# A change to a kernel

A Trainium2 kernel in raw Bass. Each change is traced through the code before it is run; then its result is given, and at the end why.

## The inputs

From the reference program:

~~~python
D_MODEL = 1024
BATCH = 1
SEQ = 256
DEPTH = 2
ROPE_THETA = 500000.0
NORM_EPS = 1e-6
LN_EPS = 1e-5
Q_BLOCK = 128
N_EVEN = (DEPTH + 1) // 2
N_ODD = DEPTH // 2
A_WIDTH = D_MODEL // 2
A_QK_DIM = 64
A_HEADS = A_WIDTH // (2 * A_QK_DIM)
A_V_DIM = 2 * A_QK_DIM
A_ROT = A_QK_DIM // 4
B_WIDTH = D_MODEL // 2
B_GROUPS = 4
B_GROUP_CH = B_WIDTH // B_GROUPS
B_CHUNK = 128
EVEN_IN = 3 * A_WIDTH + 2 * B_WIDTH
C_WIDTH = D_MODEL // 2
C_WINDOWS = (2, 4, 8, 16)
C_GROUPS = len(C_WINDOWS)
C_GROUP_CH = C_WIDTH // C_GROUPS
D_HEADS = 8
D_NOPE = 64
D_ROPE = 32
D_V = 64
D_Q_RANK = 384
D_KV_RANK = 256
D_WIDTH = D_HEADS * D_V
ODD_IN = C_WIDTH + D_Q_RANK + D_KV_RANK + D_ROPE
FFN_DENSE = 2816
N_EXPERTS = 8
TOP_K = 2
FFN_EXPERT = 3584
kernel_name = "hybrid_diffattn_sgu_pool_mla_moe"
~~~

The reference program's inputs, by name, type and shape:

~~~text
x: float32 [1, 256, 1024]
norm_mix_even: float32 [1, 1024]
w_in_even: float32 [1, 1024, 2560]
lam_q1: float32 [1, 64]
lam_k1: float32 [1, 64]
lam_q2: float32 [1, 64]
lam_k2: float32 [1, 64]
subln_g: float32 [1, 128]
sgu_ln_g: float32 [1, 512]
sgu_ln_b: float32 [1, 512]
sgu_w: float32 [1, 4, 128, 128]
sgu_b: float32 [1, 4, 128]
w_out_even: float32 [1, 1024, 1024]
norm_ffn_even: float32 [1, 1024]
ffn_wg: float32 [1, 1024, 2816]
ffn_wu: float32 [1, 1024, 2816]
ffn_wd: float32 [1, 2816, 1024]
norm_mix_odd: float32 [1, 1024]
w_in_odd: float32 [1, 1024, 1184]
pool_w: float32 [1, 4, 128, 128]
pool_scale: float32 [1, 512]
q_norm_g: float32 [1, 384]
w_uq: float32 [1, 384, 768]
kv_norm_g: float32 [1, 256]
w_ukv: float32 [1, 256, 1024]
w_out_odd: float32 [1, 1024, 1024]
norm_ffn_odd: float32 [1, 1024]
router: float32 [1, 1024, 8]
moe_wg: float32 [1, 8, 1024, 3584]
moe_wu: float32 [1, 8, 1024, 3584]
moe_wd: float32 [1, 8, 3584, 1024]
final_norm: float32 [1024]
~~~

## The kernel

This version passes the check below. Parts that the changes do not touch are left out, as marked.

~~~python
import math
from contextlib import ExitStack
import numpy as np
import concourse.bass as bass
from concourse import mybir
F32 = mybir.dt.float32
F32R = mybir.dt.float32r
I32 = mybir.dt.int32
ALU = mybir.AluOpType
ACT = mybir.ActivationFunctionType
AX = mybir.AxisListType
P = 128
D = 1024
S = 256
T = S // P
KC = D // P
NORM_EPS = 1e-6
# ... lines 18 to 25 left out
NE, FE = 8, 3584
FB = FE // 512
SLOTS = P
EXTRA = 2 * S // (SLOTS + 1)
# ... lines 30 to 45 left out
        both = np.stack([np.cos(ang), np.sin(ang)])
# ... lines 47 to 70 left out
def trunk(nc, A, consts_d, bands_d, out):
    units, groups = [], {}
    def add(name, src, shape, quantum):
# ... lines 74 to 116 left out
    Q1 = units[-1].first + units[-1].quanta
    quanta = [(u, k) for u, unit in enumerate(units) for k in range(unit.quanta)]
    RING1, RING2, NQ = 4, 7, 4
# ... lines 120 to 146 left out
    with ExitStack() as ctx:
        def sbuf(name, shape, dt=F32, on=ctx):
            return on.enter_context(nc.sbuf_tensor(name, [P] + list(shape), dt))
        def sem(name):
            return ctx.enter_context(nc.semaphore(name))
# ... lines 152 to 159 left out
        active = ctx.enter_context(nc.sbuf_tensor("active", [1, ITEMS + 1], I32))
        expert = ctx.enter_context(nc.sbuf_tensor("expert", [1, ITEMS], I32))
        xn = sbuf("xn", [T, D])
# ... lines 163 to 166 left out
        tokens = sbuf("tokens", [T, D])
        xg_rows = sbuf("xg_rows", [D])
        y_hi = sbuf("y_hi", [D], F32R)
        gain = sbuf("gain", [D])
# ... lines 171 to 203 left out
        e2 = sbuf("e2", [MAPS, S], on=odd)
# ... lines 205 to 209 left out
        c_hi = sbuf("c_hi", [5, S], F32R, on=odd)
        c_lo = sbuf("c_lo", [5, S], F32R, on=odd)
        odd.close()
        route = ExitStack()
        xT = sbuf("xT", [KC, S], on=route)
# ... lines 215 to 230 left out
        hT_hi = sbuf("hT_hi", [2, 4, P], F32R)
        hT_lo = sbuf("hT_lo", [2, 4, P], F32R)
        y_lo = sbuf("y_lo", [D], F32R)
        pick = sbuf("pick", [T, SLOTS])
        pickT = sbuf("pickT", [S], F32R)
        ring_b = sbuf("ring_b", [RING2 - RING1, 4096])
        g_act = xn[:, 0, 0:512]
        g_mul = xn[:, 0, 512:1024]
        y_kept = xn[:, 1, :]
        e_first = xn[:, 0, :].rearrange("p (m k) -> p m k", m=MAPS)
        kf = xn[:, :, 0:768].rearrange("p t (m d) -> p t m d", m=MAPS)
        bands = eT2[:, :, :, :].rearrange("p t m q -> p (t m q)")[:, 0:4 * 384].rearrange("p (g s) -> p g s", g=4)
        pooledT = qf[:, :, :, :].rearrange("p t m d -> p (t m d)")[:, 0:4 * S].rearrange("p (g s) -> p g s", g=4)
        qf_junk = qf[:, :, :, :].rearrange("p t m d -> p t (m d)")
        ps = ctx.enter_context(nc.psum_tensor("ps", [P, 8, 512], F32))
        flat = ps[:, :, :].rearrange("p b n -> p (b n)")
        xs = nc.dram_tensor("xs", (ITEMS + 1, P, D), F32, kind="Internal").ap()
        def st(name, k=0, n=None):
            at, w = dict(SSQ=(0, 8), MS=(8, 8), ROOT=(16, 8), NEGMAX=(24, 8), ESUM=(32, 8), MAX=(40, 8), EINV=(48, 8),
                         SUM=(56, 2), NEGMU=(58, 2), VSQ=(60, 2), LDOT=(62, 2), LEXP=(64, 2), NLAM=(66, 1), TMP=(67, 1),
                         JUNK=(68, 1), MARK=(69, 1), LEFT=(70, 1), NEGMAX1=(72, 8), ESUM1=(80, 8),
                         EINV1=(88, 8), RSTD=(96, 2), LNBIAS=(98, 2), RSTDQK=(100, 4),
                         SUBC=(104, 1), TABLE=(105, 1))[name]
            return stats[:, at + k:at + k + (w if n is None else n)]
# ... lines 255 to 257 left out
        ident = con("ident")
        def slot(s):
            return ring_a[:, s] if s < RING1 else ring_b[:, s - RING1]
        ident_in, const_in, x_in, lead_gain_in, grow_in, gain_in, even_in, bands_in, odd_in, rw_in = map(sem, (
            "ident_in", "const_in", "x_in", "lead_gain_in", "grow_in", "gain_in", "even_in", "bands_in", "odd_in", "rw_in"))
        loaded = [sem(f"loaded{s}") for s in range(RING2)]
        first_in = [sem(f"first_in{k}") for k in range(units[0].quanta - 1)]
        hi_done, lo_done, q_used = sem("hi_done"), sem("lo_done"), sem("q_used")
        t_ready = [sem("t_ready0"), sem("t_ready1")]
        t_free = [sem("t_free0"), sem("t_free1")]
        t_head, evacuated, kv_first = map(sem, ("t_head", "evacuated", "kv_first"))
        lead_gain_turned, lead_gain_done, gains_turned, gains_done = map(sem, (
            "lead_gain_turned", "lead_gain_done", "gains_turned", "gains_done"))
        ssq_done, ms_done, root_done, rstd_done = map(sem, ("ssq_done", "ms_done", "root_done", "rstd_done"))
        dve_chain = sem("dve_chain")
        lam_dot, lam_exp, roped = sem("lam_dot"), sem("lam_exp"), sem("roped")
        mu_done, vsq_done, ln_ready, ln_step, ln_applied = map(sem, (
            "mu_done", "vsq_done", "ln_ready", "ln_step", "ln_applied"))
        sgu_masked, ob_done, oa_done, od_done = map(sem, ("sgu_masked", "ob_done", "oa_done", "od_done"))
        scored, sc_read, negmax, exped, combined, o_ready = map(sem, (
            "scored", "sc_read", "negmax", "exped", "combined", "o_ready"))
        diag_done, row_done, fgate = sem("diag_done"), sem("row_done"), sem("fgate")
        fsilu, fmul, f_head, f_done, down_added = map(sem, ("fsilu", "fmul", "f_head", "f_done", "down_added"))
        kpe_done = sem("kpe_done")
        h_done = sem("h_done")
        logits_done, top_done, top_exp, sel_done, routed = map(sem, (
            "logits_done", "top_done", "top_exp", "sel_done", "routed"))
        rwg_done = sem("rwg_done")
        xn_done = sem("xn_done")
        zeroed, xs_cleared, rows_done, xs_in, xg_loaded = map(sem, (
            "zeroed", "xs_cleared", "rows_done", "xs_in", "xg_loaded"))
        y_out, y_stored, kept_in, kept_added = map(sem, ("y_out", "y_stored", "kept_in", "kept_added"))
        picked, gathered, pickT_ready, pickT_done, xg_head, xg_rest = map(sem, (
            "picked", "gathered", "pickT_ready", "pickT_done", "xg_head", "xg_rest"))
        silu_done, mul_done, hT_ready, hT_head, hT_rest = map(sem, (
# ... lines 293 to 300 stand in the diff
        def emptied(k):
            return t_free[k % 2], k // 2 + 1
        def fbank(k):
            return k % 2 if fills["mix_odd"] <= k < fills["mix_odd"] + 4 else 6 + k % 2
        EV = dict(q=1, k=2, vb=3, ub=4, v=5, cq=6, ckv=7, uq0=8, uq1=9, ukv0=10, ukv1=11, pool=12)
        @block.sync
        def _(sp):
# ... lines 308 to 330 left out
            def load(j, i, ex, wait=True):
                kind, f = ORDER[j]
                if wait:
                    sp.wait_ge(lo_done, Q1 + QI * i + 4 * (j - RING2 + 1))
# ... lines 335 to 367 left out
            extra_count = sp.value_load(active[0:1, 0:1], min_val=0, max_val=EXTRA)
            with sp.Fori(NE, ITEMS) as i:
                with sp.If(extra_count + NE - i > 0):
# ... lines 371 to 374 left out
            for t in range(T):
                sp.wait_ge((out_ready, out_ready1)[t], 1)
                sp.dma_start(out[0].rearrange("(t p) d -> p t d", p=P)[:, t], xn[:, t, :]).then_inc(stored, 16)
            sp.wait_ge(stored, 16 * T)
        @block.gpsimd
        def _(pool):
            def gains(*parts):
                at = 0
                for v, w in parts:
                    pool.dma_start(gain[:, at:at + w], v.partition_broadcast(P)).then_inc(gain_in, 16)
# ... lines 385 to 396 left out
            pool.wait_ge(gain_in, 16 * 2)
            pool.wait_ge(ln_ready, 1)
            for t in range(T):
                vg = proj[:, t, 2048:2560]
                pool.tensor_scalar(vg, vg, st("ROOT", t, 1), st("LNBIAS", t, 1), ALU.mult, ALU.add).then_inc(ln_step, 1)
                pool.wait_ge(ln_step, 2 * t + 1)
                pool.tensor_tensor(vg, vg, gain[:, 0:512], ALU.mult).then_inc(ln_step, 1)
                pool.wait_ge(ln_step, 2 * t + 2)
                pool.tensor_tensor(vg, vg, gain[:, 512:1024], ALU.add).then_inc(ln_applied, 1)
            pool.wait_ge(ln_applied, 2)
            gains((A["norm_ffn_odd"][0], D))
# ... lines 408 to 414 left out
            pool.dma_start(xs.rearrange("n p d -> p n d"), zeros[:, :].rearrange("p (u d) -> p u d", u=1).to_broadcast(
                [P, ITEMS + 1, D])).then_inc(xs_cleared, 16)
            pool.wait_ge(xn_done, T)
            gains((A["final_norm"], D))
            pool.wait_ge(xs_cleared, 16)
            pool.wait_ge(rows_done, 1)
            for t in range(T):
                for n in range(2):
                    pool.indirect_dma_start(xs.rearrange("n p d -> (n p) d"),
                                            bass.IndirectOffsetOnAxis(row_of[:, t, n:n + 1], 0), tokens[:, t, :],
                                            None).then_inc(xs_in, 16)
            pool.wait_ge(xs_in, 16 * 2 * T)
            pool.wait_ge(gathered, 1)
            pool.wait_ge(y_stored, 16 * (NE - 1) + 1)
            for n in range(2):
                if n:
                    pool.wait_ge(kept_added, T)
# ... lines 432 to 437 stand in the diff
            heads_made = [0]
            copy = nc.scalar.activation
            for name in GCOLS:
                a = GCOLS[name]
                k = {"q_norm_g": 3, "kv_norm_g": 2, "subln_g": 1}.get(name, KC)
                act.dma_start(grow[a:a + k, :], A[name][0].rearrange("(c p) -> c p", p=P)).then_inc(
                    lead_gain_in if name == "norm_mix_even" else grow_in, 16)
            def hi_upto(n):
                while split[0] < min(n, Q1):
# ... lines 447 to 453 left out
                    if q >= NQ:
                        act.wait_ge(q_used, q - NQ + 1)
                    copy(w_hi[:, q % NQ, 0:w], slot(u % RING1)[:, k * w:(k + 1) * w], ACT.Copy).then_inc(hi_done, 1)
                    split[0] += 1
            def norm_sums(srcs, junk):
                for c, src in enumerate(srcs):
                    copy(junk[c], src, ACT.Square, accum_out=st("SSQ", c, 1)).then_inc(ssq_done, 1)
            def half_sums(half, tiles=range(T), junk=xn):
                for t in tiles:
                    cols = slice(512 * half, 512 * half + 512)
                    copy(junk[:, t, cols], h[:, t, cols], ACT.Square,
                         accum_out=st("SSQ", 2 * half + t, 1)).then_inc(ssq_done, 1)
            def root(n, w, at=0):
                act.wait_ge(ms_done, n)
                copy(st("ROOT", at, w), st("MS", at, w), ACT.Sqrt).then_inc(root_done, 1)
            def head(name, f, dst, chunks=2, base=0, g=None, each=None):
                k = fills[name] + f
                act.wait_ge(*filled(k))
                src = ps[:, fbank(k), 0:256 * chunks].rearrange("p (c s) -> p c s", c=chunks)
                c0 = base + 2 * f
                if g is None:
                    ins = copy(dst[:, c0:c0 + chunks, :], src, ACT.Copy, scale=1.0 if each is None else each)
                else:
                    for c in range(chunks):
                        at = GCOLS[g] + 2 * f + c
                        ins = copy(dst[:, c0 + c, :], src[:, c, :], ACT.Copy, scale=gcol[:, at:at + 1])
                ins.then_inc(t_head, 1)
            def head_tile(name, t, each=1.0):
                k = fills[name] + t
                act.wait_ge(*filled(k))
                copy(xt_hi[:, 4:8, P * t:P * (t + 1)], ps[:, 6 + k % 2, :].rearrange("p (c s) -> p c s", c=4), ACT.Copy,
                     scale=each).then_inc(t_head, 1)
            def evac(k, dst, src):
                act.wait_ge(*filled(k))
                copy(dst, src, ACT.Copy).then_inc(t_free[k % 2], 1)
# ... lines 489 to 492 left out
            def exponentials(L, ee, qt, maps):
# ... lines 494 to 496 left out
                for m in maps:
                    ins = copy(mine[:, m, 0:w], mine[:, m, 0:w], ACT.Exp, bias=st(neg, m, 1), accum_out=st(total, m, 1))
                return ins
            act.wait_ge(ident_in, 16)
            copy(st("TABLE"), ident[:, 0:1], ACT.Copy)
# ... lines 502 to 506 left out
            norm_sums([h[:, t, :] for t in range(T)], [xn[:, t, :] for t in range(T)])
# ... lines 508 to 511 left out
            for t in range(T):
                ins = copy(proj[:, t, 0:512], ps[:, t, :], ACT.Copy, scale=st("RSTD", t, 1))
# ... lines 514 to 519 left out
            for t in range(T):
                ins = copy(proj[:, t, 512:1024], ps[:, 2 + t, :], ACT.Copy, scale=st("RSTD", t, 1))
# ... lines 522 to 528 left out
            for t in range(T):
                ins = copy(proj[:, t, 2048:2560], ps[:, t, :], ACT.Gelu_apprx_tanh, scale=st("RSTD", t, 1),
                           accum_out=st("SUM", t, 1))
            ins.then_inc(evacuated, 1)
            act.wait_ge(mu_done, 1)
            for t in range(T):
                copy(e[:, 2 * t:2 * t + 2, :], proj[:, t, 2048:2560].rearrange("p (a s) -> p a s", a=2),
                     ACT.Square, bias=st("NEGMU", t, 1), accum_out=st("VSQ", t, 1)).then_inc(vsq_done, 1)
# ... lines 537 to 540 left out
            copy(st("LEXP"), st("LDOT"), ACT.Exp).then_inc(lam_exp, 1)
# ... lines 542 to 588 left out
            for f, w in enumerate(widths):
# ... lines 590 to 594 left out
                copy(x, x, ACT.Silu).then_inc(fsilu, 1)
# ... lines 596 to 599 left out
                copy(f_hi[:, f % 2, 0:c, :], x, ACT.Copy).then_inc(f_head, 1)
# ... lines 601 to 630 left out
            for t in range(T):
                copy(qf_junk[:, t, 0:CKV], proj2[:, t, 896:896 + CKV], ACT.Square,
                     accum_out=st("SSQ", 2 + t, 1)).then_inc(ssq_done, 1)
# ... lines 634 to 640 left out
            for t in range(T):
                copy(qf[:, t, :, :].rearrange("p m d -> p (m d)"), flat[:, 1024 * t:1024 * t + 768], ACT.Copy,
                     scale=st("RSTDQK", t, 1)).then_inc(evacuated, 1)
            hi_upto(first("ukv") + 4)
            for t in range(T):
                act.wait_ge(*((kv_first, 1) if t == 0 else (q_used, end("ukv"))))
                src = flat[:, 2048 * (1 - t):2048 * (1 - t) + 1024].rearrange("p (m d) -> p m d", m=MAPS)
                copy(kf[:, t, :, 0:D_NOPE], src[:, :, 0:D_NOPE], ACT.Copy, scale=st("RSTDQK", 2 + t, 1))
                copy(kv[:, t, :, D_NOPE:2 * D_NOPE], src[:, :, D_NOPE:2 * D_NOPE], ACT.Copy,
# ... lines 650 to 662 left out
            for t in range(T):
                ins = copy(proj2[:, t, 0:512], ps[:, 2 + t, :], ACT.Copy, scale=st("RSTD", t, 1))
# ... lines 665 to 670 left out
            for f in range(4):
# ... lines 672 to 675 left out
                copy(xt_hi[:, f, :], ps[:, 6 + k % 2, 0:256], ACT.Copy, scale=pool_s[:, f:f + 1]).then_inc(t_head, 1)
# ... lines 677 to 690 left out
            half_sums(0)
            hi_upto(Q1)
            evac(fills["router"], xT[:, 0:2, :], ps[:, 6 + fills["router"] % 2, :].rearrange("p (c s) -> p c s", c=2))
            act.wait_ge(h_done, 4)
            half_sums(1, (0,))
            k = fills["router"] + 2
            evac(k, xT[:, 4:6, :], ps[:, 6 + k % 2, :].rearrange("p (c s) -> p c s", c=2))
            half_sums(1, (1,))
            root(8, 2)
            act.wait_ge(top_done, 1)
            copy(wts[:, :, 1:2], wts[:, :, 0:1], ACT.Exp).then_inc(top_exp, 1)
            assert split[0] == Q1
            def expert_head(i, q):
# ... lines 704 to 707 left out
                act.wait_ge(q_used, Q1 + QI * i + q - NQ + 1)
                nc.scalar.activation(w_hi[:, (Q1 + q) % NQ, 0:1024], slot(j % RING2)[:, 1024 * k:1024 * k + 1024],
                                     ACT.Copy).then_inc(hi_done, 1)
            def gathered_heads(n):
                act.wait_ge(gathered, n + 1)
                nc.scalar.activation(xg_hi[:, :, :], ps[:, 0:2, :].rearrange("p b (c s) -> p (b c) s", s=P),
                                     ACT.Copy).then_inc(xg_head, 1)
            def y_rows(i, half):
                if half == 0:
                    act.wait_ge(y_stored, 16 * i + 1)
                    act.wait_ge(q_used, Q1 + QI * (i + 1))
# ... lines 719 to 731 stand in the diff
                    while done[0] < n:
                        expert_head(i, done[0])
                        done[0] += 1
                def heads_ahead(unit):
                    heads_upto(min(4 * (pos_of[unit] + 1) + NQ - 1, QI))
                def hT_heads(f):
                    act.wait_ge(hT_ready, FB * i + f + 1)
                    nc.scalar.activation(hT_hi[:, f % 2], ps[:, 7, :].rearrange("p (c s) -> p c s", c=4),
                                         ACT.Copy).then_inc(hT_head, 1)
                for f in range(FB):
# ... lines 742 to 755 stand in the diff
                if not by_product:
                    gathered_heads(i + 1)
                if not by_product:
                    heads_upto(QI + NQ)
                    y_rows(i, 0)
                    heads_upto(QI + NQ + 1)
                    y_rows(i, 1)
                    heads_upto(QI + AHEAD)
            for q in range(NQ - 1):
                expert_head(0, q)
            gathered_heads(0)
            copy(st("MARK"), ident[:, 0:1], ACT.Copy).then_inc(y_out, 1)
            copy(st("LEFT"), ident[:, 0:1], ACT.Copy).then_inc(y_stored, 1)
            for q in range(NQ - 1, AHEAD):
# ... lines 770 to 773 left out
            act.wait_ge(routed, 1)
            extra_count = act.value_load(active[0:1, 0:1], min_val=0, max_val=EXTRA)
            with act.Fori(NE, ITEMS) as i:
                with act.If(extra_count + NE - i > 0):
                    y_heads(i - 1)
                    gathered_heads(i)
# ... lines 780 to 791 stand in the diff
            chain = [0]
            split = [0]
            v = nc.vector
            def link(ins):
                chain[0] += 1
                ins.then_inc(dve_chain, 1)
                dve.wait_ge(dve_chain, chain[0])
            def lo_upto(n):
                while split[0] < min(n, Q1):
# ... lines 801 to 804 left out
                    v.tensor_tensor(w_lo[:, q % NQ, 0:w], slot(u % RING1)[:, k * w:(k + 1) * w],
                                    w_hi[:, q % NQ, 0:w].bitcast(F32), ALU.subtract).then_inc(lo_done, 1)
                    split[0] += 1
            ssq = [0]
            roots = [0]
            heads_seen = [0]
            def mean_eps(w, width, eps=NORM_EPS, src="SSQ"):
                v.tensor_scalar(st("MS", 0, w), st(src, 0, w), 1.0 / width, eps, ALU.mult, ALU.add).then_inc(ms_done, 1)
# ... lines 813 to 816 left out
            def rstd(halves=True):
                ssq[0] += 4 if halves else 2
                dve.wait_ge(ssq_done, ssq[0])
                if halves:
                    link(v.tensor_tensor(st("SSQ", 0, 2), st("SSQ", 0, 2), st("SSQ", 2, 2), ALU.add))
                mean_eps(2, D)
# ... lines 823 to 825 left out
            def rest(name, f, dst, chunks=2, base=0, g=None, each=None):
# ... lines 827 to 829 left out
                src = ps[:, fbank(k), 0:256 * chunks].rearrange("p (c s) -> p c s", c=chunks)
                hi, lo = (d[:, base + 2 * f:base + 2 * f + chunks, :] for d in dst)
                if g is not None:
                    for c in range(chunks):
# ... lines 834 to 854 left out
            def rope(x, tab, half, G, tmp):
# ... lines 856 to 864 left out
                return v.tensor_tensor(x2, tmp[2], tmp[3], ALU.add)
# ... lines 866 to 877 left out
            def scores0(L, scale, bank):
                dve.wait_ge(scored, 3 * L + 1)
                v.scalar_tensor_tensor(out=e_first, in0=ps[:, bank:bank + 2, :].rearrange("p b (m k) -> p (b m) k", k=P),
                                       scalar=scale, in1=causal, op0=ALU.mult, op1=ALU.add).then_inc(sc_read, 1)
# ... lines 882 to 884 left out
            def scores1(L, ee, scale, bank, half):
# ... lines 886 to 889 left out
                v.scalar_tensor_tensor(out=mine[:, :, P:S], in0=sc[:, :, P:S], scalar=scale, in1=causal[:, 0:4, :],
                                       op0=ALU.mult, op1=ALU.add).then_inc(sc_read, 1)
# ... lines 892 to 990 left out
            def subnorm(qt):
# ... lines 992 to 997 left out
                v.tensor_scalar(st("MS", 4 * qt, 4), st("SSQ", 4 * qt, 4), 1.0 / P, NORM_EPS, ALU.mult,
                                ALU.add).then_inc(ms_done, 1)
# ... lines 1000 to 1031 left out
            v.tensor_copy(rrow[:, :], ps[:, 6 + k % 2, 0:S]).then_inc(t_free[k % 2], 1)
            row = rrow[:, :].rearrange("p (u s) -> p u s", u=1)
            for f, w in enumerate(widths):
# ... lines 1035 to 1042 left out
                v.tensor_tensor(x, ps[:, a:a + c, 0:256], row.to_broadcast([P, c, S]), ALU.mult).then_inc(fgate, 1)
# ... lines 1044 to 1068 left out
            dve.wait_ge(ssq_done, ssq[0])
            v.tensor_scalar(st("MS", 0, 2), st("SSQ", 0, 2), 1.0 / CQ, NORM_EPS, ALU.mult, ALU.add)
            v.tensor_scalar(st("MS", 2, 2), st("SSQ", 2, 2), 1.0 / CKV, NORM_EPS, ALU.mult, ALU.add).then_inc(ms_done, 1)
# ... lines 1072 to 1139 left out
            dve.wait_ge(gain_in, 16 * 3)
            for half in range(2):
                cols = slice(512 * half, 512 * half + 512)
# ... lines 1143 to 1166 left out
            for half in range(2):
                cols = slice(512 * half, 512 * half + 512)
                ins = v.scalar_tensor_tensor(out=tokens[:, 1, cols], in0=h[:, 1, cols], scalar=st("RSTD", 1, 1),
                                             in1=gain[:, cols], op0=ALU.mult, op1=ALU.mult)
# ... lines 1171 to 1176 left out
            link(v.tensor_scalar(place[:, :, :], ps[:, 6 + k % 2, 0:T * NE].rearrange("p (t n) -> p t n", t=T), 1.0, None,
                                 ALU.add))
            link(v.tensor_tensor(place[:, :, :], place[:, :, :], sel[:, :, :], ALU.mult))
            link(v.tensor_scalar(slot_of[:, :, 0:NE], place[:, :, :], -1.0, None, ALU.add))
            def gates():
                dve.wait_ge(top_exp, 1)
                link(v.tensor_scalar(wts[:, :, 2:3], wts[:, :, 1:2], 1.0, None, ALU.add))
# ... lines 1184 to 1189 left out
                link(v.tensor_tensor(gate[:, :, :], gate[:, :, :], gtmp[:, :, :], ALU.add))
                v.tensor_copy(gate_of[:, :, 0:NE], gate[:, :, :])
            def extras():
# ... lines 1193 to 1195 left out
                link(v.reduce_sum(over[:, 1, :], cmp1[:, 0], AX.X))
                v.tensor_scalar(place[:, :, :], slot_of[:, :, 0:NE], -float(SLOTS), None, ALU.add)
# ... lines 1198 to 1202 left out
                v.reduce_sum(over[:, 3, 0:EXTRA], one, AX.X)
                which = con("iota8").rearrange("p (u b) -> p u b", u=1).to_broadcast([P, EXTRA, NE])
                link(v.tensor_tensor(cmp2[:, 1, 0:EXTRA, :], one, which, ALU.mult))
                v.reduce_sum(over[0:1, 0, 0:1], over[0:1, 3, 0:EXTRA], AX.X)
                link(v.reduce_sum(over[:, 2, 0:EXTRA], cmp2[:, 1, 0:EXTRA, :], AX.X))
                v.tensor_copy(active[0:1, 0:1], over[0:1, 0, 0:1])
                v.tensor_copy(expert[0:1, NE:ITEMS], over[0:1, 2, 0:EXTRA])
                for src, dst in ((place, slot_of), (gate, gate_of)):
# ... lines 1211 to 1214 left out
                    link(v.reduce_sum(dst[:, :, NE:ITEMS], cmp1[:, :, 0:EXTRA, :], AX.X))
                v.memset(st("JUNK"), 0.0).then_inc(routed, 1)
                dve.wait_ge(routed, 1)
            def token_rows():
# ... lines 1219 to 1223 left out
                v.scalar_tensor_tensor(out=rows[:, :, :], in0=nth, scalar=float(SLOTS), in1=slots, op0=ALU.mult, op1=ALU.add)
                used = over[:, 3, 0:EXTRA].rearrange("p (u n) -> p u n", u=1).to_broadcast([P, T, EXTRA])
                link(v.tensor_tensor(valid[:, :, NE:ITEMS], valid[:, :, NE:ITEMS], used, ALU.mult))
                link(v.scalar_tensor_tensor(out=rows[:, :, :], in0=rows[:, :, :], scalar=1.0, in1=valid[:, :, :], op0=ALU.add,
                                            op1=ALU.mult))
                for t in range(T):
                    v.reduce_sum(row_f[:, t, 0:1], rows[:, t, :], AX.X)
                    ins = v.reduce_max(row_f[:, t, 1:2], rows[:, t, :], AX.X)
                link(ins)
                link(v.tensor_tensor(row_f[:, :, 0:1], row_f[:, :, 0:1], row_f[:, :, 1:2], ALU.subtract))
                v.tensor_scalar(row_of[:, :, :], row_f[:, :, :], -1.0, None, ALU.add).then_inc(rows_done, 1)
            def kept_gates():
                kept = NE - 1
                for n in range(2):
# ... lines 1238 to 1240 left out
                    link(v.reduce_sum(gate_kept[:, :, n:n + 1], valid[:, :, 0:kept], AX.X))
            def expert_rest(i, q):
                j, k = q // 4, q % 4
                dve.wait_ge(hi_done, Q1 + QI * i + q + 1)
                v.tensor_tensor(w_lo[:, (Q1 + q) % NQ, 0:1024], slot(j % RING2)[:, 1024 * k:1024 * k + 1024],
                                w_hi[:, (Q1 + q) % NQ, 0:1024].bitcast(F32), ALU.subtract).then_inc(lo_done, 1)
            def choose(n):
                for t in range(T):
                    ins = v.tensor_scalar(pick[:, t, :], con("iota"), slot_of[:, t, bass.ds(n, 1)], None, ALU.is_equal)
                ins.then_inc(picked, 1)
            def gathered_rests(n):
                dve.wait_ge(xg_head, n + 1)
                v.tensor_tensor(xg_lo[:, :, :], ps[:, 0:2, :].rearrange("p b (c s) -> p (b c) s", s=P),
                                xg_hi[:, :, :].bitcast(F32), ALU.subtract).then_inc(xg_rest, 1)
            def kept_rows(n, t):
                dve.wait_ge(kept_in, 16 * T * (n + 1))
                if n:
# ... lines 1258 to 1279 stand in the diff
                    while done[0] < n:
                        expert_rest(i, done[0])
                        done[0] += 1
                def rests_ahead(unit):
                    rests_upto(min(4 * (pos_of[unit] + 1) + NQ - 1, QI))
                def hT_rests(f):
                    dve.wait_ge(hT_head, FB * i + f + 1)
                    v.tensor_tensor(hT_lo[:, f % 2], ps[:, 7, :].rearrange("p (c s) -> p c s", c=4),
                                    hT_hi[:, f % 2].bitcast(F32), ALU.subtract).then_inc(hT_rest, 1)
                for f in range(FB):
# ... lines 1290 to 1293 left out
                    dve.wait_ge(silu_done, FB * i + f + 1)
                    if f:
                        dve.wait_ge(hT_ready, FB * i + f)
                    v.tensor_tensor(g_mul, g_act, ps[:, 2 * (f % 2) + 1, :], ALU.mult).then_inc(mul_done, 1)
                    if by_product and f == 0:
# ... lines 1299 to 1302 left out
                hT_rests(FB - 1)
                if not by_product:
# ... lines 1305 to 1310 left out
            for q in range(NQ - 1):
# ... lines 1312 to 1314 left out
            expert_rest(0, NQ - 1)
            extras()
            token_rows()
            for q in range(NQ, AHEAD):
                expert_rest(0, q)
            kept_gates()
            with dve.Fori(0, NE - 1) as i:
                item_rests(i, AHEAD, False)
            item_rests(NE - 1, AHEAD, True, kept=True)
# ... lines 1324 to 1348 stand in the diff
        def _(pe):
            def bank_free(k):
                if k >= 2:
                    pe.wait_ge(*emptied(k - 2))
            def three(out_, a_hi, a_lo, q, c0, c1, first, last):
                pe.matmul(out_, a_hi, w_hi[:, q, c0:c1], start=first, stop=False)
                pe.matmul(out_, a_hi, w_lo[:, q, c0:c1], start=False, stop=False)
                return pe.matmul(out_, a_lo, w_hi[:, q, c0:c1], start=False, stop=last)
            def turn(name, f, src, chunks=2):
                k = fills[name] + f
                bank_free(k)
                for c in range(chunks):
                    for t in range(T):
                        ins = pe.transpose(ps[:, fbank(k), 256 * c + P * t:256 * c + P * (t + 1)], src(2 * f + c, t), ident)
                ins.then_inc(t_ready[k % 2], 1)
            def keep_pace(n, bank, w):
                for _ in range(n):
                    pe.matmul(ps[:, bank, 0:w], ident, table[:, 0:w], start=True, stop=True)
            def h_chunk(c, t):
                return h[:, t, P * c:P * (c + 1)]
            def turn_qk(name, f, w, src):
                k = fills[name] + f
                bank_free(k)
                for mm in range(2):
                    for t in range(T):
                        ins = pe.transpose(ps[0:w, 6 + k % 2, 256 * mm + P * t:256 * mm + P * (t + 1)],
                                           src(2 * (f % 4) + mm, t), ident)
                ins.then_inc(t_ready[k % 2], 1)
            def turn_probs(name, f, src):
                k = fills[name] + f
                bank_free(k)
                for m in range(4):
                    ins = pe.transpose(ps[:, 6 + k % 2, P * m:P * (m + 1)], src(m), ident)
                ins.then_inc(t_ready[k % 2], 1)
            def projection(q, kq, w, banks, tiles=range(T)):
                for t in tiles:
                    for c in range(2):
                        kc = 2 * kq + c
                        ins = three(ps[:, banks[t], 0:w], xt_hi[:, kc, P * t:P * (t + 1)], xt_lo[:, kc, P * t:P * (t + 1)],
                                    q % NQ, c * w, (c + 1) * w, kc == 0, kc == KC - 1)
# ... lines 1389 to 1394 left out
            def scores_second(qt_, kt_, w, bank, half):
                for m in range(4):
                    ins = pe.matmul(ps[:, bank + m // 2, S * (m % 2):S * (m % 2 + 1)], qt_[0:w, 4 * half + m, P:S],
                                    kt_[0:w, 4 * half + m, 0:S], start=True, stop=True)
                ins.then_inc(scored, 1)
            def mix_rows(q, c, a_hi, a_lo, banks, first):
                for t in range(T):
                    for half in range(2):
                        ins = three(ps[:, banks[t] + half, :], a_hi[:, c, P * t:P * (t + 1)], a_lo[:, c, P * t:P * (t + 1)],
                                    q % NQ, 512 * half, 512 * half + 512, first, False)
                ins.then_inc(q_used, 1)
            def attention_tile(q, kq, half, banks, t):
                for c in range(2):
                    kc = 4 + 2 * kq + c
                    ins = three(ps[:, banks[t] + half, :], xt_hi[:, kc, P * t:P * (t + 1)],
                                xt_lo[:, kc, P * t:P * (t + 1)], q % NQ, 512 * c, 512 * c + 512, False, kc == KC - 1)
# ... lines 1411 to 1426 left out
            def turn_tile(name, t, src):
                k = fills[name] + t
                bank_free(k)
                for c in range(4):
                    ins = pe.transpose(ps[:, 6 + k % 2, P * c:P * (c + 1)], src(c), ident)
# ... lines 1432 to 1434 left out
            pe.transpose(ps[:, 5, 0:KC], grow[0:KC, :], ident[0:KC, 0:KC]).then_inc(lead_gain_turned, 1)
# ... lines 1436 to 1443 left out
            for kq in range(4):
# ... lines 1445 to 1448 left out
                if kq == 0:
                    pe.wait_ge(grow_in, 16 * 6)
                    pe.transpose(ps[:, 4, 0:NG], grow[0:NG, :], ident[0:NG, 0:NG]).then_inc(gains_turned, 1)
# ... lines 1452 to 1787 left out
            def gather(n, moved):
                if moved:
                    pe.wait_ge(xg_loaded, 16 * n)
                else:
                    pe.wait_ge(picked, 1)
                for c in range(KC):
                    o = ps[:, c // 4, P * (c % 4):P * (c % 4 + 1)]
                    if moved:
                        ins = pe.transpose(o, xg_rows[:, P * c:P * (c + 1)], ident)
                    else:
                        for t in range(T):
                            ins = pe.matmul(o, tokens[:, t, P * c:P * (c + 1)], pick[:, t, :], start=(t == 0),
                                            stop=(t == T - 1))
                ins.then_inc(gathered, 1)
            def gate_up(i, part, quanta_of, first, f):
                for kq in quanta_of:
                    q = 4 * first + kq
                    pe.wait_ge(lo_done, Q1 + QI * i + q + 1)
                    for c in range(2):
                        kc = 2 * kq + c
                        ins = three(ps[:, 2 * (f % 2) + part, :], xg_hi[:, kc, :], xg_lo[:, kc, :], (Q1 + q) % NQ,
# ... lines 1809 to 1814 stand in the diff
                        pe.wait_ge(hT_rest, FB * i + f)
                    for c in range(4):
                        ins = pe.transpose(ps[:, 7, P * c:P * (c + 1)], g_mul[:, P * c:P * (c + 1)], ident)
                    ins.then_inc(hT_ready, 1)
                def down(f, chunks=range(4)):
                    pe.wait_ge(hT_rest, FB * i + f + 1)
# ... lines 1821 to 1829 stand in the diff
                for f in range(FB):
                    if f >= 2:
                        pe.wait_ge(mul_done, FB * i + f - 1)
# ... lines 1833 to 1850 stand in the diff
                    gather(i + 1, True)
# ... lines 1852 to 1882 stand in the diff
                item(i, False)
            item(NE - 1, True)
            pe.wait_ge(routed, 1)
# ... lines 1886 to 1893 stand in the diff
       "pool_w", "pool_scale", "q_norm_g", "w_uq", "kv_norm_g", "w_ukv", "w_out_odd", "norm_ffn_odd", "router",
       "moe_wg", "moe_wu", "moe_wd", "final_norm"]
def kernel(**inputs):
    import numpy as np
    import concourse.bacc as bacc
    from concourse.bass_utils import run_bass_kernel_spmd as run
# ... lines 1900 to 1904 left out
    out = nc.dram_tensor("out_0", (1, S, D), F32, kind="ExternalOutput").ap()
# ... lines 1906 to 1908 left out
~~~

## The check

Each version is built for the chip and then run in the instruction-level simulator with its race detector on. The run must end, and the outputs must be finite and agree with the reference within bounds. A version can fail by a data race, a semaphore race, a deadlock, NaN or inf, wrong values, a read of memory that it has not written, or a refusal by the build. The simulator fills memory that was never written with NaN and refuses most reads of bytes that still belong to an earlier tile.

## Change 1, to the kernel above

~~~diff
--- before.py
+++ after.py
@@ -293,8 +293,13 @@
             "silu_done", "mul_done", "hT_ready", "hT_head", "hT_rest"))
         y_head, y_rest, scattered, added, last_added = map(sem, (
             "y_head", "y_rest", "scattered", "added", "last_added"))
-        y_half, scale_ready, out_ready, out_ready1, stored = map(sem, (
-            "y_half", "scale_ready", "out_ready", "out_ready1", "stored"))
+        y_piece, scale_ready, out_ready, out_ready1, stored = map(sem, (
+            "y_piece", "scale_ready", "out_ready", "out_ready1", "stored"))
+        gain_applied = sem("gain_applied")
+        piece_cols = (slice(0, 512), slice(512, 768), slice(768, 1024))
+        piece_of_y = (ps[:, 4, :], ps[:, 5, 0:256], ps[:, 6, 0:256])
+        piece_rows = ((ps[:, 2, :], ps[:, 4, :]), (ps[:, 3, 0:256], ps[:, 5, 0:256]), (ps[:, 0, 0:256], ps[:, 6, 0:256]))
+        PIECES = len(piece_cols)
         block = ctx.enter_context(nc.Block())
         def filled(k):
             return t_ready[k % 2], k // 2 + 1
@@ -432,6 +437,11 @@
                 for t in range(T):
                     pool.indirect_dma_start(tokens[:, t, :], None, xs.rearrange("n p d -> (n p) d"),
                                             bass.IndirectOffsetOnAxis(row_of[:, t, n:n + 1], 0)).then_inc(kept_in, 16)
+            pool.wait_ge(gain_in, 16 * 4)
+            for n in range(2):
+                pool.wait_ge(last_added, T * (n + 1))
+                pool.tensor_tensor(xn[:, 1, piece_cols[n]], h[:, 1, piece_cols[n]], gain[:, piece_cols[n]],
+                                   ALU.mult).then_inc(gain_applied, 1)
         @block.scalar
         def _(act):
             split = [0]
@@ -719,13 +729,12 @@
                 nc.scalar.activation(y_kept[:, 512 * half:512 * half + 512], ps[:, 4 + half, :],
                                      ACT.Copy).then_inc(y_out, 1)
             def y_heads(i):
-                for half in range(2):
-                    if half == 0:
-                        act.wait_ge(y_half, i - NE + 2)
+                for n in range(PIECES):
+                    if n < PIECES - 1:
+                        act.wait_ge(y_piece, (PIECES - 1) * (i - NE + 1) + n + 1)
                     else:
                         act.wait_ge(q_used, Q1 + QI * (i + 1))
-                    nc.scalar.activation(y_hi[:, 512 * half:512 * half + 512], ps[:, 4 + half, :],
-                                         ACT.Copy).then_inc(y_head, 1)
+                    nc.scalar.activation(y_hi[:, piece_cols[n]], piece_of_y[n], ACT.Copy).then_inc(y_head, 1)
             def item_heads(i, start, by_product):
                 done = [start]
                 def heads_upto(n):
@@ -742,14 +751,14 @@
                     if f:
                         heads_ahead(("gate", f))
                         hT_heads(f - 1)
+                    if by_product and f == 1:
+                        act.wait_ge(pickT_ready, i - NE + 2)
+                        nc.scalar.activation(pickT[:, :], ps[:, 6, 0:S], ACT.Copy).then_inc(pickT_done, 1)
                     heads_ahead(("up", f))
                     act.wait_ge(q_used, Q1 + QI * i + 4 * (pos_of[("up", f)] + 1))
                     if f:
                         act.wait_ge(mul_done, FB * i + f)
                     nc.scalar.activation(g_act, ps[:, 2 * (f % 2), :], ACT.Silu).then_inc(silu_done, 1)
-                    if by_product and f == 3:
-                        act.wait_ge(pickT_ready, i - NE + 2)
-                        nc.scalar.activation(pickT[:, :], ps[:, 6, 0:S], ACT.Copy).then_inc(pickT_done, 1)
                 heads_upto(QI - 3)
                 hT_heads(FB - 1)
                 heads_upto(QI)
@@ -780,12 +789,14 @@
                     item_heads(i, 0, True)
             copy(st("TABLE"), ident[:, 0:1], ACT.Sqrt)
             y_heads(extra_count + NE - 1)
-            for half in range(2):
+            for n in range(PIECES):
                 for t in range(T):
-                    act.wait_ge(last_added, T * half + t + 1)
-                    half_sums(half, (t,), tokens)
+                    act.wait_ge(last_added, T * n + t + 1)
+                    copy(tokens[:, t, piece_cols[n]], h[:, t, piece_cols[n]], ACT.Square,
+                         accum_out=st("SSQ", T * n + t, 1)).then_inc(ssq_done, 1)
             root(9, 2)
-            act.wait_ge(scale_ready, 3)
+            act.wait_ge(scale_ready, 2)
+            act.wait_ge(gain_applied, 2)
             copy(xn[:, 1, :], xn[:, 1, :], ACT.Copy, scale=st("ROOT", 1, 1)).then_inc(out_ready1, 1)
         @block.vector
         def _(dve):
@@ -1258,22 +1269,25 @@
                     dve.wait_ge(kept_added, T)
                 v.scalar_tensor_tensor(out=h[:, t, :], in0=tokens[:, t, :], scalar=gate_kept[:, t, n:n + 1], in1=h[:, t, :],
                                        op0=ALU.mult, op1=ALU.add).then_inc(kept_added, 1)
-            def y_rests(n, half):
-                dve.wait_ge(y_head, 2 * n + half + 1)
-                v.tensor_tensor(y_lo[:, 512 * half:512 * half + 512], ps[:, 4 + half, :],
-                                y_hi[:, 512 * half:512 * half + 512].bitcast(F32),
+            def y_rests(n, piece):
+                cols = piece_cols[piece]
+                dve.wait_ge(y_head, PIECES * n + piece + 1)
+                v.tensor_tensor(y_lo[:, cols], piece_of_y[piece], y_hi[:, cols].bitcast(F32),
                                 ALU.subtract).then_inc(y_rest, 1)
-            def add_rows(i, n, signal, half):
-                cols = slice(512 * half, 512 * half + 512)
-                dve.wait_ge(scattered, 2 * n + half + 1)
+            def add_rows(i, n, signal, piece):
+                cols = piece_cols[piece]
+                dve.wait_ge(scattered, PIECES * n + piece + 1)
                 for t in range(T):
-                    v.scalar_tensor_tensor(out=h[:, t, cols], in0=ps[:, 2 * (t + 1) + half, :],
+                    v.scalar_tensor_tensor(out=h[:, t, cols], in0=piece_rows[piece][t],
                                            scalar=gate_of[:, t, bass.ds(i, 1)], in1=h[:, t, cols],
                                            op0=ALU.mult, op1=ALU.add).then_inc(signal, 1)
-            def with_gain(half, after):
-                cols = slice(512 * half, 512 * half + 512)
-                dve.wait_ge(last_added, after)
-                v.tensor_tensor(xn[:, 1, cols], h[:, 1, cols], gain[:, cols], ALU.mult).then_inc(scale_ready, 1)
+            def add_expert(i, n, signal):
+                y_rests(n, 0)
+                y_rests(n, 1)
+                add_rows(i, n, signal, 0)
+                y_rests(n, 2)
+                add_rows(i, n, signal, 1)
+                add_rows(i, n, signal, 2)
             def item_rests(i, start, by_product, kept=False):
                 done = [start]
                 def rests_upto(n):
@@ -1324,25 +1338,21 @@
             extra_count = dve.value_load(active[0:1, 0:1], min_val=0, max_val=EXTRA)
             with dve.Fori(NE, ITEMS) as i:
                 with dve.If(extra_count + NE - i > 0):
-                    for half in range(2):
-                        y_rests(i - NE, half)
-                        add_rows(i - 1, i - NE, added, half)
+                    add_expert(i - 1, i - NE, added)
                     gathered_rests(i)
                     item_rests(i, 0, True)
             dve.wait_ge(gain_in, 16 * 4)
             dve.wait_ge(y_stored, 16 * (NE - 1) + 1)
-            y_rests(extra_count, 0)
-            add_rows(extra_count + NE - 1, extra_count, last_added, 0)
-            y_rests(extra_count, 1)
-            with_gain(0, T)
-            add_rows(extra_count + NE - 1, extra_count, last_added, 1)
-            with_gain(1, 2 * T)
-            ssq[0] += 4
+            add_expert(extra_count + NE - 1, extra_count, last_added)
+            dve.wait_ge(last_added, PIECES * T)
+            v.tensor_tensor(xn[:, 1, piece_cols[2]], h[:, 1, piece_cols[2]], gain[:, piece_cols[2]],
+                            ALU.mult).then_inc(scale_ready, 1)
+            ssq[0] += PIECES * T
             dve.wait_ge(ssq_done, ssq[0])
-            link(v.tensor_tensor(st("SSQ", 0, 2), st("SSQ", 0, 2), st("SSQ", 2, 2), ALU.add))
-            mean_eps(2, D)
+            link(v.reduce_sum(st("SSQ", 6, 2), st("SSQ", 0, 6).rearrange("p (n t) -> p t n", n=PIECES), AX.X))
+            v.tensor_scalar(st("MS", 0, 2), st("SSQ", 6, 2), 1.0 / D, NORM_EPS, ALU.mult, ALU.add).then_inc(ms_done, 1)
             inverse(2).then_inc(scale_ready, 1)
-            dve.wait_ge(scale_ready, 3)
+            dve.wait_ge(scale_ready, 2)
             v.scalar_tensor_tensor(out=xn[:, 0, :], in0=h[:, 0, :], scalar=st("ROOT", 0, 1),
                                    in1=gain[:, :], op0=ALU.mult, op1=ALU.mult).then_inc(out_ready, 1)
         @block.tensor
@@ -1809,6 +1819,8 @@
                                     512 * c, 512 * c + 512, kc == 0, kc == KC - 1)
                     ins.then_inc(q_used, 1)
             def item(i, by_product):
+                y_parts = tuple(zip(piece_of_y, piece_cols)) if by_product else tuple(
+                    (ps[:, 4 + half, :], slice(512 * half, 512 * half + 512)) for half in range(2))
                 def hidden(f):
                     pe.wait_ge(mul_done, FB * i + f + 1)
                     if f:
@@ -1821,9 +1833,9 @@
                     for c in chunks:
                         q = 4 * pos_of[("down", f)] + c
                         pe.wait_ge(lo_done, Q1 + QI * i + q + 1)
-                        for half in range(2):
-                            ins = three(ps[:, 4 + half, :], hT_hi[:, f % 2, c, :], hT_lo[:, f % 2, c, :], (Q1 + q) % NQ,
-                                        512 * half, 512 * half + 512, f == 0 and c == 0, f == FB - 1 and c == 3)
+                        for y, cols in y_parts:
+                            ins = three(y, hT_hi[:, f % 2, c, :], hT_lo[:, f % 2, c, :], (Q1 + q) % NQ,
+                                        cols.start, cols.stop, f == 0 and c == 0, f == FB - 1 and c == 3)
                         ins.then_inc(q_used, 1)
                 pe.wait_ge(xg_head, i + 1)
                 pe.wait_ge(xg_rest, i + 1)
@@ -1833,18 +1845,20 @@
                     gate_up(i, 0, range(4), pos_of[("gate", f)], f)
                     if f:
                         hidden(f - 1)
+                    if f == 1 and by_product:
+                        pe.wait_ge(picked, i - NE + 3)
+                        for t in range(T):
+                            ins = pe.transpose(ps[:, 6, P * t:P * (t + 1)], pick[:, t, :], ident)
+                        ins.then_inc(pickT_ready, 1)
                     gate_up(i, 1, range(4), pos_of[("up", f)], f)
                     if f == 1 and not by_product:
                         pe.wait_ge(y_out, 2 * i + 1)
                     elif f == 1:
                         pe.wait_ge(y_out, 2 * NE - 1)
+                    if f == 1 and by_product:
+                        pe.wait_ge(pickT_done, i - NE + 2)
                     if f:
                         down(f - 1, range(4 if f < FB - 1 else 2))
-                    if f == 2 and by_product:
-                        pe.wait_ge(picked, i - NE + 3)
-                        for t in range(T):
-                            ins = pe.transpose(ps[:, 6, P * t:P * (t + 1)], pick[:, t, :], ident)
-                        ins.then_inc(pickT_ready, 1)
                 hidden(FB - 1)
                 down(FB - 2, range(2, 4))
                 if not by_product:
@@ -1852,31 +1866,33 @@
                 if not by_product:
                     down(FB - 1)
                     return
-                def last_down(half, chunks):
+                def last_down(piece, chunks):
+                    cols = piece_cols[piece]
                     for c in chunks:
                         q = 4 * pos_of[("down", FB - 1)] + c
-                        if half == 0:
+                        if piece == 0:
                             pe.wait_ge(lo_done, Q1 + QI * i + q + 1)
-                        ins = three(ps[:, 4 + half, :], hT_hi[:, (FB - 1) % 2, c, :], hT_lo[:, (FB - 1) % 2, c, :], (Q1 + q) % NQ,
-                                    512 * half, 512 * half + 512, False, c == 3)
-                        if half:
+                        ins = three(piece_of_y[piece], hT_hi[:, (FB - 1) % 2, c, :], hT_lo[:, (FB - 1) % 2, c, :], (Q1 + q) % NQ,
+                                    cols.start, cols.stop, False, c == 3)
+                        if piece == PIECES - 1:
                             ins.then_inc(q_used, 1)
                     return ins
-                def scatter(half):
-                    pe.wait_ge(y_rest, 2 * (i - NE + 1) + half + 1)
+                def scatter(piece):
+                    cols = piece_cols[piece]
+                    pe.wait_ge(y_rest, PIECES * (i - NE + 1) + piece + 1)
                     for t in range(T):
-                        o = ps[:, 2 * (t + 1) + half, :]
-                        pe.matmul(o, pickT[:, P * t:P * (t + 1)], y_hi[:, 512 * half:512 * half + 512], start=True, stop=False)
-                        ins = pe.matmul(o, pickT[:, P * t:P * (t + 1)], y_lo[:, 512 * half:512 * half + 512], start=False,
-                                        stop=True)
+                        o = piece_rows[piece][t]
+                        pe.matmul(o, pickT[:, P * t:P * (t + 1)], y_hi[:, cols], start=True, stop=False)
+                        ins = pe.matmul(o, pickT[:, P * t:P * (t + 1)], y_lo[:, cols], start=False, stop=True)
                     ins.then_inc(scattered, 1)
                 pe.wait_ge(hT_rest, FB * i + FB)
-                last_down(0, range(4)).then_inc(y_half, 1)
-                last_down(1, range(3))
-                pe.wait_ge(pickT_done, i - NE + 2)
+                last_down(0, range(4)).then_inc(y_piece, 1)
+                last_down(1, range(4)).then_inc(y_piece, 1)
+                last_down(2, range(1))
                 scatter(0)
-                last_down(1, range(3, 4))
+                last_down(2, range(1, 4))
                 scatter(1)
+                scatter(2)
             gather(0, False)
             keep_pace(4, 5, 256)
             with pe.Fori(0, NE - 1) as i:
@@ -1886,8 +1902,8 @@
             extra_count = pe.value_load(active[0:1, 0:1], min_val=0, max_val=EXTRA)
             with pe.Fori(NE, ITEMS) as i:
                 with pe.If(extra_count + NE - i > 0):
+                    pe.wait_ge(added, PIECES * T * (i - NE + 1))
                     gather(i, True)
-                    pe.wait_ge(added, 4 * (i - NE + 1))
                     item(i, True)
 INS = ["x", "norm_mix_even", "w_in_even", "lam_q1", "lam_k1", "lam_q2", "lam_k2", "subln_g", "sgu_ln_g", "sgu_ln_b",
        "sgu_w", "sgu_b", "w_out_even", "norm_ffn_even", "ffn_wg", "ffn_wu", "ffn_wd", "norm_mix_odd", "w_in_odd",
~~~

### Trace

1. The diff, hunk by hunk.
   - Names: `y_half` becomes `y_piece`; `gain_applied`, `piece_cols` (512, 256, 256), `piece_of_y` (bank 4, bank 5 low half, bank 6 low half) and `piece_rows` (banks 2/4, 3/5, 0/6) are new.
   - Pool: two gain multiplies into `xn[:, 1, ...]` at the end.
   - Scalar: `y_heads` runs over three pieces; the `pickT` copy moves from f=3 to f=1; the final sums go into six SSQ columns; the last wait is split over `scale_ready` and `gain_applied`.
   - Vector: `add_expert` replaces the half sequence; the SSQ reduction changes.
   - Tensor: `item` writes y in pieces when `by_product`; the `pick` transpose moves to f=1; `last_down` and `scatter` take pieces; `gather(i, True)` moves ahead of the wait on `added`.

2. PSUM map of a by_product item. Gate/up use `2 * (f % 2) + part`, banks 0 to 3. Bank 7 holds hT, banks 4, 5 and 6 hold y, and bank 6 also holds the pick transposes at f=1. Each y piece has one bank. Its start flag falls at `f == 0 and c == 0`, its stop at c == 3 of the last down. The Trainium skill (PSUM) says a first matmul clears the written-bits of its whole bank. With one group per bank, no group clears another.

3. Does bank 6 get overwritten before `pickT` is read? PE at f=1: gate, `hidden(0)`, transposes into bank 6, up, `pe.wait_ge(pickT_done, i - NE + 2)`, then `down(0)`. For i=NE-1 the count is 1, for i=NE it is 2. Scalar copies once per by_product item. The wait closes it.

4. Does the moved Scalar copy deadlock? Scalar at f=1: `heads_ahead(("gate",1))`, `hT_heads(0)`, the copy waiting on `pickT_ready`, then `heads_ahead(("up",1))`. PE reaches the transposes after gate 1 and `hidden(0)`, needing no up-1 quantum. It also needs `picked` at i-NE+3: 2 for i=NE-1, after `choose(0)` gave 1. The Vector line that issues it is in the left-out block after `if by_product and f == 0:`, following `mul_done` of f=0. That block's printed condition puts `choose` at f=0, ahead of Vector's f=1 wait, so PE can proceed. If `choose` overwrote `pick` for a later item, the previous transposes are complete through `pickT_done`.

5. Does writing `pickT` at f=1 of item i overtake the previous scatter's reads? Scatter(2) of item i-1 ends in `scattered`; Vector passes it before `added`. PE's transposes follow in PE order, and matmuls complete in order. `pickT_ready` of item i follows scatter(2), so the Scalar write is ordered.

6. Last down quanta. `last_down(0, range(4))` waits on `lo_done` for each q; piece 1 reuses the same quanta; piece 2 posts `q_used` four times. Total q_used per item: 4 per unit as before. Piece 0 needs all four quanta in NQ=4 slots before any q_used of this unit: the preceding q_used values free all four, and before the change the same four were held by half 0. `heads_upto(QI)` is issued before `y_heads`. No cycle.

7. Does `y_heads(i)` read finished y? Piece 0 waits `2 * (i - NE + 1) + 1`: i=NE-1 gives 1, piece 1 gives 2; i=NE gives 3 and 4. PE posts two per item. Piece 2 waits `q_used, Q1 + QI * (i + 1)`, which is met at the fourth piece-2 post. All match.

8. Does scatter write banks still in use? Piece 0 writes banks 2 and 4. Bank 4 holds y piece 0, read by Scalar's head and Vector's rest; `y_rest` count 1 comes after both. Bank 2 was used by gate f=5; FB is 7, so the last f is 6, in banks 0 and 1. Bank 2's reads are complete by the last `mul_done`. Piece 1 writes banks 3 and 5: bank 5 is read by head/rest 1, `y_rest` count 2. Piece 2 writes bank 0 and bank 6: bank 0 belongs to gate f=6, read before `hidden(6)`'s mul_done; bank 6 is read by rest 2, count 3.

9. Engines against banks, and Vector order: rest 0 (4), rest 1 (5), rows 0 (2, 4), rest 2 (6), rows 1 (3, 5), rows 2 (0, 6). PE: `last_down(2, range(1))`, scatter(0), `last_down(2, range(1, 4))`, scatter(1), scatter(2). rest 2 needs head 2, which needs the last q_used, after scatter 0 only. rows 0 waits scattered 1; nothing closes a cycle. Scatter 1 in banks 3/5 and Vector's rows 0 in 2/4 are disjoint, as are scatter 2 in 0/6 and rows 1 in 3/5.

10. Semaphore bases. `y_rests(i - NE)`: `PIECES * n + piece + 1`, PE's `PIECES * (i - NE + 1) + piece + 1` with PE's i one smaller, equal. For the final call n=extra_count, i=extra_count+NE-1. `added` posts 6 per extra; item NE waits `PIECES * T * 1 = 6`. Vector in Fori i=NE posts those 6 before `gathered_rests(NE)`.

11. Now the moved gather. `gather(i, True)` writes banks 0 and 1: `o = ps[:, c // 4, ...]`. Before the change scatter used banks 2 to 5, so gather was free of it. Now piece 2, tile 0 is `ps[:, 0, 0:256]`. But the diff puts `pe.wait_ge(added, ...)` first and gather after? Reading the hunk's signs: the context shows `If`, then `+ pe.wait_ge(added, PIECES * T * (i - NE + 1))`, `gather(i, True)`, and the removed wait below. So step 1 misnamed the move: the wait now precedes gather. All six adds, the one that reads bank 0 among them, are complete before it is transposed over. Does the earlier wait deadlock? `added` needs only the prior item's scatter and Scalar's `y_heads(i - 1)`, ahead of `gathered_heads(i)`. No cycle.

12. Is xn's tile 1 free for Pool's multiply? `y_kept` was `xn[:, 1, :]`, stored to xs; Pool waited `y_stored, 16 * (NE - 1) + 1` earlier, so that DMA read is complete. e_first, g_act, g_mul use tile 0. Pool waits `last_added` 2 and 4. Vector posts t=0, t=1 per piece, so 2 covers both tiles of columns 0:512 and 4 covers 512:768. `gain_in` 64 is loaded. All operands are SBUF float32, legal on Pool.

13. Pool's program order: its gathers into `tokens` come earlier, and Scalar's junk squares write `tokens`. The `kept_in` completions are read by Vector's `kept_rows` before `last_added`. Tensor reads `tokens` in gather(0) only. Pool and Scalar both read `h`; Vector writes different columns.

14. Final sums. Scalar waits `T * n + t + 1` up to 6 and writes SSQ columns 0 to 5. Vector waits for six. The rearrange "(n t) -> p t n" sums columns t, t+2, t+4, writing 6 and 7; SSQ has 8 columns. No overlap. `ms_done` rises once for `root(9, 2)`. `scale_ready`: piece-2 multiply and `inverse`, two in all. Scalar waits 2 plus `gain_applied` 2, covering all three pieces. The Vector multiply waits `last_added` 6. SSQ's older readers are behind `root(8, 2)`.

15. `y_parts` for the plain items keeps halves in 4 and 5. Item NE-1's first down writes 4, 5, 6 after `y_out` 2*NE-1 = 15: the MARK and seven items' two posts. Bank 6's earlier readers, the router turns and the left-out `place` read among them, are all ahead of `picked`, hence ahead of PE's transposes. Item NE's down(0) into 4 to 6 follows `added`. Gate f=1 writes bank 2, f=0 banks 0/1 after `xg_head` and `xg_rest`.

16. Weighing. The riskiest new access is scatter piece 2 into bank 0, against gather's transposes and the last gate; the moved wait on `added` and `mul_done` close it. Second is y piece 2 in bank 6 after the pick transposes, closed by `pickT_done`. The residual risk is the left-out Vector block that issues `choose`. No fault is found, so a pass is forecast.

Verdict before the run: it passes the check (chance of passing: 83 in 100).

### Result

The version passed the check. It also gave the right result on a Trainium2 chip.

## Why change 1 passed

A near version failed with a data race:

~~~text
PsumBankConflict: PSUM bank conflict (core 0): Activation READ(ps) and the earlier PE WRITE(ps) both use PSUM bank 5, partitions 0-31, and nothing orders them: the earlier instruction is PE instruction #6638 and engine Activation is only synchronized with PE instructions through #6635.
Prior Instruction I-8350 :  PE Matmult out=[dt.float32@ps_set+2816:[[4096, 128], [1, 256]]] in=[dt.float32r@w_hi_set+3912:[[4192, 128], [1, 256]], dt.float32r@hT_lo_set:[[1024, 128], [1, 128]]] start_tensor_calc=False stop_tensor_calc=False tile_size=(128, 128) tile_position=(0, 0)  update:S[q_used]++1
[cut]
~~~

From that version to this one (the hunks that bear on the fault; 5 others are left out):

~~~diff
--- before.py
+++ after.py
@@ -298,6 +298,6 @@
         gain_applied = sem("gain_applied")
         piece_cols = (slice(0, 512), slice(512, 768), slice(768, 1024))
-        piece_of_y = (ps[:, 4, :], ps[:, 5, 0:256], ps[:, 5, 256:512])
-        piece_rows = ((ps[:, 2, :], ps[:, 4, :]), (ps[:, 3, 0:256], ps[:, 1, 0:256]), (ps[:, 0, 0:256], ps[:, 5, 0:256]))
+        piece_of_y = (ps[:, 4, :], ps[:, 5, 0:256], ps[:, 6, 0:256])
+        piece_rows = ((ps[:, 2, :], ps[:, 4, :]), (ps[:, 3, 0:256], ps[:, 5, 0:256]), (ps[:, 0, 0:256], ps[:, 6, 0:256]))
         PIECES = len(piece_cols)
         block = ctx.enter_context(nc.Block())
@@ -752,4 +752,7 @@
                         heads_ahead(("gate", f))
                         hT_heads(f - 1)
+                    if by_product and f == 1:
+                        act.wait_ge(pickT_ready, i - NE + 2)
+                        nc.scalar.activation(pickT[:, :], ps[:, 6, 0:S], ACT.Copy).then_inc(pickT_done, 1)
                     heads_ahead(("up", f))
                     act.wait_ge(q_used, Q1 + QI * i + 4 * (pos_of[("up", f)] + 1))
@@ -1844,4 +1846,9 @@
                     if f:
                         hidden(f - 1)
+                    if f == 1 and by_product:
+                        pe.wait_ge(picked, i - NE + 3)
+                        for t in range(T):
+                            ins = pe.transpose(ps[:, 6, P * t:P * (t + 1)], pick[:, t, :], ident)
+                        ins.then_inc(pickT_ready, 1)
                     gate_up(i, 1, range(4), pos_of[("up", f)], f)
                     if f == 1 and not by_product:
@@ -1849,11 +1856,8 @@
                     elif f == 1:
                         pe.wait_ge(y_out, 2 * NE - 1)
+                    if f == 1 and by_product:
+                        pe.wait_ge(pickT_done, i - NE + 2)
                     if f:
                         down(f - 1, range(4 if f < FB - 1 else 2))
-                    if f == 2 and by_product:
-                        pe.wait_ge(picked, i - NE + 3)
-                        for t in range(T):
-                            ins = pe.transpose(ps[:, 6, P * t:P * (t + 1)], pick[:, t, :], ident)
-                        ins.then_inc(pickT_ready, 1)
                 hidden(FB - 1)
                 down(FB - 2, range(2, 4))
~~~

The easiest break is in the overlap of the last down projection with Scalar's head copies. Right after `last_down(1, range(4)).then_inc(y_piece, 1)` PE issues `last_down(2, range(1))`, while `y_heads` may be copying piece 1. Nothing orders those two. They are safe because `piece_of_y` puts piece 1 in `ps[:, 5, 0:256]` and piece 2 in `ps[:, 6, 0:256]`.

The near version kept piece 2 in `ps[:, 5, 256:512]`. Its message names PE #6638 with output at `ps_set+2816`. That is 5 * 512 + 256, so bank 5's upper half. The matmul updates `q_used` and multiplies `hT_lo` by `w_hi`, so it is the last of a `three` for piece 2. Activation is synchronized only through #6635, three matmuls earlier, likely the last of piece 1. The Scalar read is likely the piece 1 copy. Disjoint columns do not help: the message and the Trainium skill (PSUM) both judge by bank and 32-partition quadrant.

Bank 6 then had to be cleared of the `pick` transposes before `down(0)`. They now come at f == 1, Scalar copies `pickT` there, and `pe.wait_ge(pickT_done, i - NE + 2)` holds the first y write. `scatter(1)` writes bank 5 only after piece 1's `y_rest`.

The trace in hindsight. The forecast was right. Step 2 ("Each y piece has one bank") holds the deciding fact, but uses it only for written-bits. No step sets `last_down(2, range(1))` against Scalar's read of piece 1, and step 16 names bank 0 and the pick transposes as the risks. Steps 3, 8 and 11 close those with correct counts.

Step 1 is false: "`gather(i, True)` moves ahead of the wait on `added`". The new wait, `PIECES * T * (i - NE + 1)`, stands before `gather(i, True)`, and the old one after it is removed; step 11 corrects this. Step 15 is wrong to call the `place` read left out: the line that reads `ps[:, 6 + k % 2, 0:T * NE]` into `place` is printed, and only the value of `k` is not shown. Its order before `picked` holds, since `slot_of` is made from `place` before `choose` reads it.

Step 4 placed `choose` in the left-out block after `if by_product and f == 0:`, a guess. The pass settles that doubt for the simulated run, and the chip run gave the right result.

To carry over. When a PSUM result is split into pieces so that one engine reads a finished piece while PE writes the next, check that the two pieces lie in different banks, since disjoint columns of one bank still conflict. If a piece moves to another bank, check that bank's earlier readers are waited for before its first write.
